# Attention, recurrent and two MLP sublayers with modulated layer norms

A Trainium2 kernel in Tile, and a series of changes to it. Each change is traced through the code, then its result is given.

The code first records every instruction as an `Op` in `Program`, with views of symbolic tiles, and `add` derives `deps` from overlapping column and partition masks and from the change of owner of a tag. `schedule()` then simulates five engine clocks, a DMA clock and eight PSUM banks, and returns the ops sorted by `start` and `idx`. `emit` issues that list under `tc.manual_schedule()`, creating each real tile at its first access in pools with one slot per SBUF tag and eight PSUM slots. Most weights arrive as units of up to 1024 columns in four `raw` buffers, are split into a high and a low part in six `w` tiles, and `mm3` multiplies them with three matmuls per product. Attention works head by head with scores, softmax with a sink, transposes and a value product, and the MLP and recurrent parts use the same unit stream.

## The inputs

The reference program's inputs, by name, type and shape:

~~~text
x: float32 [1, 512, 1024]
c: float32 [1, 1024]
ada_w: float32 [2, 2, 1024, 3072]
ada_b: float32 [2, 2, 3072]
ln_g: float32 [2, 2, 1024]
ln_b: float32 [2, 2, 1024]
attn_w_in: float32 [1, 1024, 1536]
attn_w_out: float32 [1, 1024, 1024]
attn_sinks: float32 [1, 8]
rnn_w_in: float32 [1, 1024, 3072]
rnn_conv_w: float32 [1, 4, 1536]
rnn_conv_b: float32 [1, 1536]
rnn_w_a: float32 [1, 2, 16, 96, 96]
rnn_b_a: float32 [1, 2, 1536]
rnn_w_x: float32 [1, 2, 16, 96, 96]
rnn_b_x: float32 [1, 2, 1536]
rnn_lam: float32 [1, 2, 1536]
rnn_w_out: float32 [1, 1536, 1024]
mlp_w1: float32 [2, 1024, 4096]
mlp_w2: float32 [2, 4096, 1024]
~~~

## The kernel

This version passes the check below. Parts that the changes do not touch are left out, as marked.

~~~python
import math
from contextlib import ExitStack
import numpy as np
import concourse.bass as bass
import concourse.tile as tile
from concourse import mybir
F32 = mybir.dt.float32
F32R = mybir.dt.float32r
AF = mybir.ActivationFunctionType
ALU = mybir.AluOpType
D = 1024
S = 512
KT = 8
TB = 4
NH = 8
D_RNN = 1536
D_FF = 4096
BW = 96
ALPHA = 4.0 ** 0.25
EPS = 1e-5
QSCALE = 128 ** -0.5
THETA = 500000.0
N_WQ = 8
N_ATTN = N_WQ + 2 + 3 + 8
N_MLP = 64
U_ATTN = 0
U_MLP0 = U_ATTN + N_ATTN
U_RNN = U_MLP0 + N_MLP
N_RNN = 24 + 8 + 12
U_MLP1 = U_RNN + N_RNN
N_UNITS = U_MLP1 + N_MLP
def rnn_perm():
    perm = []
    for g in range(4):
        for j in range(3):
            b = 4 * g + j
            perm += list(range(b * BW, b * BW + BW))
            lo = (4 * g + 3) * BW + 32 * j
            perm += list(range(lo, lo + 32))
    return np.array(perm)
# ... lines 41 to 56 left out
def pack(inp):
# ... lines 58 to 72 left out
    W = np.zeros((N_UNITS, 128, 1024), x.dtype)
# ... lines 74 to 82 left out
    def mtile(w, m):
        return w.reshape(-1, 128, w.shape[1])[:, :, m * 128 : (m + 1) * 128].transpose(1, 0, 2).reshape(128, -1)
    def kpair(w, k, fh):
        return (
            w[k * 128 : (k + 2) * 128, fh * 512 : (fh + 1) * 512].reshape(2, 128, 512).transpose(1, 0, 2).reshape(128, 1024)
        )
# ... lines 89 to 140 left out
class Tile_:
    def __init__(self, kind, tag, n):
        self.kind, self.tag, self.n = kind, tag, n
        self.real = None
    def __getitem__(self, key):
        return View(self, 0, 128, np.arange(self.n), ())[key]
class View:
    def __init__(self, tile_, p0, p1, cols, ops):
        self.tile, self.p0, self.p1, self.cols, self.ops = tile_, p0, p1, cols, ops
    @property
    def shape(self):
        return (self.p1 - self.p0,) + self.cols.shape
    def __getitem__(self, key):
        if not isinstance(key, tuple):
            key = (key,)
        a, b, _ = key[0].indices(self.p1 - self.p0)
        cols = self.cols[key[1:]] if len(key) > 1 else self.cols
        return View(self.tile, self.p0 + a, self.p0 + b, cols, self.ops + (("i", key),))
    def rearrange(self, pat, **kw):
        cols = self.cols.reshape(next(iter(kw.values())), -1)
        return View(self.tile, self.p0, self.p1, cols, self.ops + (("r", pat, kw),))
    def bitcast(self, dt):
        return View(self.tile, self.p0, self.p1, self.cols, self.ops + (("b", dt),))
    def partition_broadcast(self, n):
        return View(self.tile, self.p0, self.p1, self.cols, self.ops + (("pb", n),))
    def mask(self):
        g = -(-self.tile.n // 32)
        m = 0
        for c in np.unique(self.cols // g):
            m |= 1 << int(c)
        out = 0
        for q in range(self.p0 // 32, (self.p1 + 31) // 32):
            out |= m << (40 * q)
        return out
    def get(self):
        v = self.tile.real[:, :]
        for op in self.ops:
            if op[0] == "i":
                v = v[op[1]]
            elif op[0] == "r":
                v = v.rearrange(op[1], **op[2])
            elif op[0] == "pb":
                v = self.tile.real[0].partition_broadcast(op[1])
            else:
                v = v.bitcast(op[1])
        return v
class Op:
    __slots__ = ("eng", "fn", "args", "kw", "cost", "prio", "deps", "users", "ndep", "table", "psum", "end", "start", "idx", "nbytes", "ins")
TABLES = {"Exp": 1, "Tanh": 1, "Sigmoid": 2, "Sqrt": 3, "Gelu_apprx_tanh": 4}
class Program:
    N_PSUM = 8
    LATENCY = {"tensor": 200, "scalar": 140, "vector": 135, "gpsimd": 120, "sync": 950}
    def latency(self, a, b):
        if a == b and a != "sync":
            return 0
        return self.LATENCY[a] + {"tensor": 80, "gpsimd": 30}.get(b, 0)
    def __init__(self):
        self.ops, self.hist, self.owner, self.offset = [], {}, {}, 0
        self.psum_left = {}
        for e in ("tensor", "scalar", "vector", "gpsimd", "sync"):
            setattr(self, e, Engine(self, e))
    def add(self, eng, fn, args, kw):
        writes, reads = [], []
        first = fn in ("matmul", "transpose", "memset", "partition_all_reduce")
        for i, a in enumerate(args):
            if isinstance(a, Tile_):
                raise TypeError
            if isinstance(a, View):
                (writes if first and i == 0 else reads).append(a)
        for k, a in kw.items():
            if isinstance(a, View):
                (writes if k in ("out", "accum_out") else reads).append(a)
        op = Op()
        op.idx = len(self.ops)
        op.eng, op.fn, op.args, op.kw = eng, fn, args, kw
        op.prio = op.idx + self.offset
        op.deps, op.users = set(), []
        op.psum = {v.tile for v in reads + writes if v.tile.kind == "ps"}
        for t in op.psum:
            self.psum_left[t] = self.psum_left.get(t, 0) + 1
        for vs, wr in ((reads, False), (writes, True)):
            for v in vs:
                key = v.tile if v.tile.kind == "ps" else (v.tile.kind, v.tile.tag)
                m = v.mask()
                if self.owner.get(key) is not v.tile:
                    v.tile.before = {o for o, _, _ in self.hist.pop(key, ())}
                    self.owner[key] = v.tile
                op.deps |= v.tile.before
                h = self.hist.setdefault(key, [])
                keep = []
                for o, om, ow in h:
                    if (om & m) and (wr or ow) and o is not op:
                        op.deps.add(o)
                    if wr and o is not op:
                        om &= ~m
                    if om:
                        keep.append((o, om, ow))
                keep.append((op, m, wr))
                self.hist[key] = keep
        self.price(op, reads, writes)
        self.ops.append(op)
    def price(self, op, reads, writes):
        n = 1
        w = writes[0] if writes else reads[0]
        for d in w.shape[1:]:
            n *= d
        op.table, op.nbytes = 0, 0
        ps = any(v.tile.kind == "ps" for v in reads)
        aps = sum(isinstance(op.kw.get(k), View) for k in ("scalar1", "scalar2", "scalar", "bias", "scale", "accum_out"))
        if op.eng == "tensor":
            op.cost = 109 if op.fn == "transpose" else max(107, n * 0.4167 + 3)
        elif op.eng == "scalar":
            op.cost = n * 0.833 + (51 if ps else 94) + 93 * aps
            op.table = TABLES.get(op.kw["func"].name, 0) if "func" in op.kw else 0
        elif op.eng == "vector":
            if op.fn == "bn_stats":
                op.cost = 602
            elif op.fn in ("tensor_scalar", "tensor_copy") and not ps:
                op.cost = n * 0.52 + 69 + 60 * aps
            else:
                op.cost = n * 1.042 + 65 + (60 if aps else 0)
        elif op.eng == "gpsimd":
            op.cost = {"memset": n * 0.85, "tensor_scalar": n * 1.05 + 105, "partition_all_reduce": n * 7.0}.get(op.fn, n * 2.105 + 147)
        else:
            p = w.shape[0]
            op.nbytes = p * n * 4
            op.cost = 480
        op.end = op.start = None
    def schedule(self):
        import heapq
        for op in self.ops:
            op.ndep = len(op.deps)
            for d in op.deps:
                d.users.append(op)
        first_use = {}
        for op in self.ops:
            for t in op.psum:
                first_use.setdefault(t, len(first_use))
        waiting_ps = sorted(first_use.values())
        import bisect
        allocated, left, free = set(), dict(self.psum_left), self.N_PSUM
        bank_at = [0.0] * self.N_PSUM
        engines = ("tensor", "scalar", "vector", "gpsimd", "sync")
        now = {e: 0.0 for e in engines}
        table = 0
        dma_free = 0.0
        pend = {e: [] for e in engines}
        avail = {e: [] for e in engines}
        order = []
        def push(op):
            t = 0.0
            for d in op.deps:
                t = max(t, d.end + self.latency(d.eng, op.eng))
            heapq.heappush(pend[op.eng], (t, op.prio, op.idx, op))
        for op in self.ops:
            if op.ndep == 0:
                push(op)
        total = len(self.ops)
        while len(order) < total:
            best = None
            for e in engines:
                p, a = pend[e], avail[e]
                if not p and not a:
                    continue
                if not a or (p and p[0][0] <= now[e]):
                    if not a:
                        now_e = max(now[e], p[0][0])
                    else:
                        now_e = now[e]
                    while p and p[0][0] <= now_e:
                        t, pr, ix, op = heapq.heappop(p)
                        heapq.heappush(a, (pr, ix, op, t))
                skipped, pick = [], None
                while a:
                    it = heapq.heappop(a)
                    op = it[2]
                    new = [t for t in op.psum if t not in allocated]
                    if new:
                        oldest = waiting_ps[0] if waiting_ps else None
                        need = len(new)
                        if free < need or (free - need < 1 and first_use[new[0]] != oldest):
                            skipped.append(it)
                            if len(skipped) > 60:
                                break
                            continue
                    pick = it
                    break
                if pick is not None and e == "scalar" and pick[2].table not in (0, table):
                    alt = []
                    while a and len(alt) < 40:
                        it = heapq.heappop(a)
                        alt.append(it)
                        if it[2].table in (0, table) and it[0] < pick[0] + 400 and not any(t not in allocated for t in it[2].psum):
                            alt[-1], pick = pick, it
                            break
                    for it in alt:
                        heapq.heappush(a, it)
                for it in skipped:
                    heapq.heappush(a, it)
                if pick is None:
                    if pend[e] :
                        t = max(now[e], pend[e][0][0])
                        cand = (t, None, e)
                        if best is None or cand[0] < best[0]:
                            best = (t, "idle", e, None)
                    continue
                st = max(now[e], pick[3])
                heapq.heappush(a, pick)
                if best is None or st < best[0] or (st == best[0] and best[1] == "idle"):
                    best = (st, "run", e, pick)
            if best is None:
                raise RuntimeError("no instruction can run: PSUM")
            st, what, e, it = best
            if what == "idle":
                if now[e] >= st:
                    t, pr, ix, op = heapq.heappop(pend[e])
                    heapq.heappush(avail[e], (pr, ix, op, t))
                else:
                    now[e] = st
                continue
            a = avail[e]
            a.remove(it)
            heapq.heapify(a)
            op = it[2]
            for t in op.psum:
                if t not in allocated:
                    allocated.add(t)
                    free -= 1
                    waiting_ps.remove(first_use[t])
                    st = max(st, bank_at.pop(0))
            cost = op.cost
            if e == "scalar" and op.table not in (0, table):
                table = op.table
                cost += 1283
            op.start = st
            if e == "sync":
                now[e] = st + op.cost
                b = max(st + 1200, dma_free)
                dma_free = b + op.nbytes / 360.0
                op.end = dma_free
            else:
                op.end = st + cost
                now[e] = op.end
            order.append(op)
            for t in op.psum:
                left[t] -= 1
                if left[t] == 0:
                    free += 1
                    bank_at.append(op.end + self.latency(e, "tensor"))
                    bank_at.sort()
            for u in op.users:
                u.ndep -= 1
                if u.ndep == 0:
                    push(u)
        order.sort(key=lambda o: (o.start, o.idx))
        return order
    def emit(self, nc, tc, pools):
        fix = lambda a: self.real(a, pools)
        with tc.manual_schedule():
            for op in self.schedule():
                args = [fix(a) for a in op.args]
                kw = {k: fix(a) for k, a in op.kw.items()}
                op.ins = getattr(getattr(nc, op.eng), op.fn)(*args, **kw)
    def real(self, a, pools):
        if not isinstance(a, View):
            return a
        t = a.tile
        if t.real is None:
            pool = pools[t.kind]
            shape = [1, t.n] if t.kind == "dr" else [128, t.n]
            tag = "ps" if t.kind == "ps" else t.tag
            t.real = pool.tile(shape, F32, tag=tag, name=tag)
        return a.get()
class Engine:
    def __init__(self, prog, name):
        self.prog, self.name = prog, name
    def __getattr__(self, fn):
        return lambda *a, **k: self.prog.add(self.name, fn, a, k)
class Kernel:
    def __init__(self, I, O):
        self.nc, self.I, self.O = Program(), I, O
        self.n_small = {}
        t = self.region
        self.NW, self.NR = 6, 4
        self.w = [t(f"w{i}", 2048) for i in range(self.NW)]
        self.raw = [t(f"raw{i}", 1024) for i in range(self.NR)]
        self.ht = t("ht", 8192)
        self.hid = [t(f"hid{i}", 512) for i in range(16)]
        self.xb = [t(f"xb{i}", 1024) for i in range(TB)]
        self.rows = [t(f"row{i}", 1024) for i in range(5)]
        self.ex = [t(f"ex{i}", 512) for i in range(17)]
        self.ident = t("ident", 128)
        self.free_w = list(range(self.NW))
        self.free_r = list(range(self.NR))
        self.unit_slot, self.unit_raw = {}, {}
        self.next_dma = self.next_conv = 0
        self.limit = N_UNITS
        self.bgq = []
        self.n_conv = 0
        self.modes = ["AV"]
        self.banned = None
    def region(self, name, n):
        return Tile_("sb", name, n)
    def renew(self, kind, idx):
        n = {"hid": 512, "xb": 1024, "ex": 512, "w": 2048}[kind]
        for i in idx:
            getattr(self, kind)[i] = self.region(f"{kind}{i}", n)
    def small(self, tag, n=4):
        i = self.n_small[tag] = self.n_small.get(tag, -1) + 1
        return self.region(f"{tag}_{i % 3}", n)[:, :]
    def ps(self):
        return Tile_("ps", "ps", 512)
    def unit_cols(self, u):
        if u < N_WQ and u % 2 == 1:
            return 128, 768
        if U_RNN <= u < U_MLP1 and self.rseq[u - U_RNN][0] == "g":
            return BW, 768
        return 128, 1024
    def dma_unit(self):
        u = self.next_dma
        if u >= self.limit or not self.free_r:
            return False
        r = self.free_r.pop(0)
        self.unit_raw[u] = r
        p, n = self.unit_cols(u)
        self.nc.sync.dma_start(out=self.raw[r][:p, :n], in_=self.I["W"][u, :p, :n])
        self.next_dma += 1
        return True
    def conv_unit(self):
# ... lines 470 to 480 left out
        if mode[0] == "A":
            self.nc.scalar.copy(out=hi, in_=src)
        elif mode[0] == "V":
            self.nc.vector.tensor_copy(out=hi, in_=src)
        else:
            self.nc.gpsimd.tensor_scalar(out=hi, in0=src, scalar1=1.0, scalar2=None, op0=ALU.mult)
        eng = self.nc.vector if mode[1] == "V" else self.nc.gpsimd
        eng.tensor_tensor(out=lo, in0=src, in1=hi.bitcast(F32), op=ALU.subtract)
        self.free_r.append(r)
        self.next_conv += 1
        self.n_conv += 1
        return True
    def prep(self, last, ahead=2):
        while self.next_conv <= min(last + ahead, self.limit - 1):
            while self.next_dma <= self.next_conv:
                assert self.dma_unit()
            if not self.conv_unit():
                break
        assert self.next_conv > last or last >= self.limit
        while self.next_dma < self.limit and self.next_dma <= last + ahead + self.NR and len(self.free_r) > self.keep_raw:
            self.dma_unit()
    keep_raw = 0
    def done(self, u):
        s = self.unit_slot.pop(u)
        if s != self.banned:
            self.free_w.append(s)
    def W(self, u, a, b, p=128):
        t = self.w[self.unit_slot[u]]
        return t[:p, a:b].bitcast(F32R), t[:p, 1024 + a : 1024 + b].bitcast(F32R)
    def mm3(self, out, l, r, start, stop):
        mm = self.nc.tensor.matmul
        (lh, ll), (rh, rl) = l, r
        mm(out, lhsT=lh, rhs=rh, start=start, stop=False, skip_group_check=True)
        mm(out, lhsT=lh, rhs=rl, start=False, stop=False, skip_group_check=True)
        mm(out, lhsT=ll, rhs=rh, start=False, stop=stop, skip_group_check=True)
    def split(self, src, hi, lo, f32=None):
        self.nc.scalar.copy(out=hi, in_=src)
        self.nc.vector.tensor_tensor(out=lo, in0=src, in1=hi.bitcast(F32), op=ALU.subtract)
    def HT(self, k, lo=0, hi=512):
        a = k * 512
        return self.ht[:, a + lo : a + hi].bitcast(F32R), self.ht[:, 4096 + a + lo : 4096 + a + hi].bitcast(F32R)
    def HID(self, k, lo=0, hi=512):
        return self.hid[2 * k][:, lo:hi].bitcast(F32R), self.hid[2 * k + 1][:, lo:hi].bitcast(F32R)
    def bg(self, n=1):
        for _ in range(n):
            if self.bgq:
                self.bgq.pop(0)()
    def flush_bg(self):
        while self.bgq:
            self.bg()
    def gemv_tasks(self, idx, part, acc, dst, sink_row=None, red=None):
        nc = self.nc
        state = {}
        def load(k):
            def f():
                if k < KT:
                    assert self.free_r
                    r = self.free_r.pop(0)
                    state[k] = r
                    nc.sync.dma_start(
                        out=self.raw[r][:, :], in_=self.I["adaw"][idx, k * 128 : (k + 1) * 128, part * D : (part + 1) * D]
                    )
                if k == 0:
                    nc.gpsimd.memset(acc, 0.0)
                    nc.sync.dma_start(out=acc[0:1, :], in_=self.I["adab"][idx : idx + 1, part * D : (part + 1) * D])
                if k > 0:
                    r = state.pop(k - 1)
                    nc.vector.scalar_tensor_tensor(
                        out=acc, in0=self.raw[r][:, :], scalar=self.sc[:, k - 1 : k], in1=acc, op0=ALU.mult, op1=ALU.add
                    )
                    self.free_r.append(r)
            return f
        def reduce():
            for h in range(2):
                c = slice(h * 512, h * 512 + 512)
                t = dst[:, c] if dst is not None else red[h][:, :]
                nc.gpsimd.partition_all_reduce(t, acc[:, c], 128, bass.bass_isa.ReduceOp.add)
                if sink_row is not None:
                    nc.sync.dma_start(out=self.mods[sink_row][0:1, c], in_=t[0:1, :])
        return [load(k) for k in range(KT + 1)] + [reduce]
    def load_ln_rows(self, i):
        nc = self.nc
        nc.sync.dma_start(out=self.rows[1][:, :], in_=self.I["lng"][i].partition_broadcast(128))
        nc.sync.dma_start(out=self.rows[2][:, :], in_=self.I["lnb"][i].partition_broadcast(128))
    def mod_rows(self, tmp):
        v = self.nc.vector
        r = self.rows
        v.scalar_tensor_tensor(out=tmp, in0=r[3][:, :], scalar=1.0, in1=r[2][:, :], op0=ALU.add, op1=ALU.mult)
        v.tensor_tensor(out=r[4][:, :], in0=r[4][:, :], in1=tmp, op=ALU.add)
        v.scalar_tensor_tensor(out=r[3][:, :], in0=r[3][:, :], scalar=1.0, in1=r[1][:, :], op0=ALU.add, op1=ALU.mult)
    def evac(self, t, fh, psum, first, final):
        nc = self.nc
        c0 = fh * 512
        xs = self.xb[t][:, c0 : c0 + 512]
        tmp = self.ex[14 + (t & 1)][:, :] if final else self.ex[1 + 2 * (t & 1)][:, :]
        nc.vector.scalar_tensor_tensor(
            out=tmp, in0=self.rows[0][:, c0 : c0 + 512], scalar=1.0, in1=psum[:, :], op0=ALU.add, op1=ALU.mult
        )
        if first:
            nc.vector.scalar_tensor_tensor(out=xs, in0=xs, scalar=ALPHA, in1=tmp, op0=ALU.mult, op1=ALU.add)
        elif final:
            nc.vector.tensor_tensor(out=xs, in0=xs, in1=tmp, op=ALU.add)
        else:
            nc.gpsimd.tensor_tensor(out=xs, in0=xs, in1=tmp, op=ALU.add)
        if final:
            if fh == 0:
                self.st[t] = self.small(f"st{t}", 12)
            nc.vector.bn_stats(out=self.st[t][:, fh * 6 : fh * 6 + 6], in_=xs)
    def ln_block(self, t, last=False):
        nc = self.nc
        v = nc.vector
# ... lines 592 to 625 left out
    def warm_sqrt(self):
        s = self.small("warm", 1)
        self.nc.scalar.activation(out=s, in_=self.eps[:, 0:1], func=AF.Sqrt)
    def m_tiles(self, units, sink, nsplit):
        i = 0
        while i < len(units):
# ... lines 632 to 645 left out
    bg_rate = 1
    def out_tiles(self, u0, npair, act, sink, t_outer):
        us = [u0 + i for i in range(npair)]
        if not t_outer:
# ... lines 650 to 701 left out
    def late_consts(self):
        nc, I = self.nc, self.I
        nc.sync.dma_start(out=self.ident[:, :], in_=I["ident"])
        nc.sync.dma_start(out=self.sinks[:, :], in_=I["sinks"])
    def rope_split(self, psum, hi, lo, tmp, sw):
        nc = self.nc
        nc.scalar.copy(out=tmp, in_=psum)
        r = tmp[0:32]
        nc.vector.stream_shuffle(out=sw[0:32], in_=r, mask=[(i + 16) % 32 for i in range(32)])
        e = nc.gpsimd
        e.tensor_tensor(out=sw[0:32], in0=sw[0:32], in1=self.sin, op=ALU.mult)
        e.tensor_tensor(out=r, in0=r, in1=self.cos, op=ALU.mult)
        e.tensor_tensor(out=r, in0=r, in1=sw[0:32], op=ALU.add)
        nc.scalar.copy(out=hi, in_=tmp)
        nc.vector.tensor_tensor(out=lo, in0=tmp, in1=hi.bitcast(F32), op=ALU.subtract)
    def attn(self):
# ... lines 718 to 720 left out
        def OT(h, lo=0, hi=512):
            if h < 4:
                return self.HID(h, lo, hi)
            a = (h - 4) * 1024
            return self.ht[:, a + lo : a + hi].bitcast(F32R), self.ht[:, a + 512 + lo : a + 512 + hi].bitcast(F32R)
        def KTt(kv, lo, hi):
            return self.HID(4 + kv, lo, hi)
        def V(t, lo, hi):
            return hid[12 + t][:, lo:hi].bitcast(F32R), hid[12 + t][:, 256 + lo : 256 + hi].bitcast(F32R)
        def Q(h, lo, hi):
            a = self.ex[2 * (h % 5)], self.ex[2 * (h % 5) + 1]
            return a[0][:, lo:hi].bitcast(F32R), a[1][:, lo:hi].bitcast(F32R)
# ... lines 733 to 772 left out
        for j in range(4):
            ada_chunk(j)
            nc.sync.dma_start(out=self.xb[j][:, :], in_=I["xT"][:, 2 * j : 2 * j + 2, :].rearrange("p a b -> p (a b)"))
            if j == 0:
                self.keep_raw = 99
                mod_cols(0)
                tiles = [self.ps() for _ in range(7)]
            else:
                mod_cols(j)
            for part in range(2):
                u = 2 * j + part
                self.prep(u, ahead=0)
                for m in range(4 if part == 0 else 3):
                    for i in range(2):
                        k = 2 * j + i
                        o = (m * 2 + i) * 128
                        self.mm3(tiles[4 * part + m][:, :], self.W(u, o, o + 128), self.HT(k), k == 0, k == KT - 1)
                self.done(u)
            if j == 0:
                self.late_consts()
                nc.sync.dma_start(out=self.rows[3][0:32, :], in_=I["rope"].rearrange("p a b -> p (a b)"))
                nc.sync.dma_start(out=mask, in_=I["mask"])
        self.keep_raw = 2
        for m in range(7):
            hi, lo = KTt(m, 0, 512) if m < 2 else Q(m - 2, 0, 512)
            self.rope_split(tiles[m][:, :], hi, lo, qf[m % 2][:, :], sw[m % 2])
        accv = self.acc2
        self.bgq += self.gemv_tasks(0, 2, accv, self.rows[0])
        u = N_WQ
        self.prep(u + 1, ahead=2)
        for t in range(TB):
            p = self.ps()
            for k in range(KT):
                uu = u + k // 4
                o = (k % 4) * 256
                self.mm3(p[:, 0:256], self.HT(k, t * 128, t * 128 + 128), self.W(uu, o, o + 256), k == 0, k == KT - 1)
            self.split(p[:, 0:256], *V(t, 0, 256))
            self.bg()
        self.done(u)
        self.done(u + 1)
        self.renew("xb", range(TB))
        pt_at = [(0, 0, 256), (1, 0, 512), (2, 0, 384), (0, 512, 768)]
        pt_n = [256, 384, 384, 256]
        q_lo = [0, 0, 128, 256]
        def PT(j, n):
            t, hi, lo = pt_at[j]
            return self.xb[t][:, hi : hi + n].bitcast(F32R), self.xb[t][:, lo : lo + n].bitcast(F32R)
        n_s = [0]
        srings = [self.xb[3][:, 0:384], self.xb[3][:, 512:896], self.ex[13][:, 0:384], self.ex[14][:, 0:384]]
        def sring():
            n_s[0] += 1
            return srings[n_s[0] % 4]
        for half in range(2):
            nc.gpsimd.memset(self.xb[1][:, half * 512 + 384 : half * 512 + 512], 0.0)
        def head(h):
            kv = h // 4
            mx, nm, den, es, rd = (self.small(n) for n in ("mx", "nm", "den", "es", "rd"))
            sv = {}
            pj = {}
            def scores(b):
                lo, hi = max(0, b - 1) * 128, min(4, b + 2) * 128
                n = hi - lo
                p = self.ps()
                self.mm3(p[:, :n], Q(h, b * 128, b * 128 + 128), KTt(kv, lo, hi), True, True)
                s = sring()[:, :n]
                mo = 128 if b == 0 else 0
                v.tensor_tensor_reduce(
                    out=s, in0=p[:, :n], in1=mask[:, mo : mo + n], scale=QSCALE, scalar=self.sinks[:, h : h + 1],
                    op0=ALU.add, op1=ALU.max, accum_out=mx[:, b : b + 1],
                )
                c = slice(b, b + 1)
                v.tensor_scalar(out=nm[:, c], in0=mx[:, c], scalar1=-1.0, scalar2=None, op0=ALU.mult)
                nc.scalar.activation(out=s, in_=s, func=AF.Exp, bias=nm[:, c], accum_out=den[:, c])
                nc.scalar.activation(out=es[:, c], in_=nm[:, c], func=AF.Exp, bias=self.sinks[:, h : h + 1])
                v.tensor_tensor(out=den[:, c], in0=den[:, c], in1=es[:, c], op=ALU.add)
                v.reciprocal(out=rd[:, c], in_=den[:, c])
                v.tensor_scalar(out=s, in0=s, scalar1=rd[:, c], scalar2=None, op0=ALU.mult)
                return s, lo // 128
            def transposes(b, s, j0):
                for i in range(s.shape[1] // 128):
                    j = j0 + i
                    if j not in pj:
                        pj[j] = self.ps()
                    o = b * 128 - q_lo[j]
                    nc.tensor.transpose(pj[j][:, o : o + 128], s[:, i * 128 : i * 128 + 128], self.ident[:, :])
            def put(j):
                hi, lo = PT(j, pt_n[j])
                self.split(pj[j][:, : pt_n[j]], hi, lo)
            for b in range(4):
                s, j0 = scores(b)
                transposes(b, s, j0)
                if b >= 1:
                    put(b - 1)
            put(3)
            o = self.ps()
            for n, j in enumerate((1, 0, 2, 3)):
                cnt = 512 if j == 1 else pt_n[j]
                q0 = q_lo[j]
                self.mm3(o[:, q0 : q0 + cnt], V(j, kv * 128, kv * 128 + 128), PT(j, cnt), n == 0, n == 3)
            self.split(o[:, :], *OT(h))
        uo = N_WQ + 5
        for h in range(3):
            head(h)
            u = N_WQ + 2 + h
            self.prep(u, ahead=2)
            p = self.ps()
            for k in range(KT):
                self.mm3(p[:, :], self.W(u, k * 128, k * 128 + 128), self.HT(k), k == 0, k == KT - 1)
            self.done(u)
            self.rope_split(p[:, :], *Q(5 + h, 0, 512), qf[h % 2][:, :], sw[h % 2])
            self.bg(3)
        self.bgq += self.gemv_tasks(1, 1, accv, self.rows[3]) + self.gemv_tasks(1, 0, accv, self.rows[4])
        self.load_ln_rows(0)
        for h in range(3, 8):
            head(h)
            self.bg(4)
        self.renew("xb", range(TB))
        for t in range(TB):
            nc.sync.dma_start(out=self.xb[t][:, :], in_=I["x"][:, t, :])
        self.renew("ex", range(10))
        self.flush_bg()
        self.mod_rows(accv)
        self.keep_raw = 0
        self.warm_sqrt()
        self.out_tiles(uo, 4, OT, lambda t, p: self.evac(t, 0, p, True, False) or self.stats(t, 0), False)
        self.out_tiles(uo + 4, 4, OT, self.last_sink(first=True), True)
    def stats(self, t, fh):
        xs = self.xb[t][:, fh * 512 : fh * 512 + 512]
        if fh == 0:
            self.st[t] = self.small(f"st{t}", 12)
        self.nc.vector.bn_stats(out=self.st[t][:, fh * 6 : fh * 6 + 6], in_=xs)
    def last_sink(self, first=False, last=False):
        def f(t, p):
            self.evac(t, 1, p, first, False if first else True)
            if first:
                self.stats(t, 1)
            self.ln_block(t, last)
        return f
    def mlp(self, u0, nsplit, last):
        nc = self.nc
        for c in range(4):
            b = u0 + c * 16
            def sink(u, p, b=b):
                i = u - b
                r = self.ex[12 + (i & 1)]
                hi, lo = self.HID(i)
                nc.scalar.activation(out=r[:, :], in_=p[:, :], func=AF.Relu)
                nc.scalar.activation(out=hi, in_=r[:, :], func=AF.Square)
                q = self.ex[5 + 2 * (i & 1)]
                nc.vector.tensor_tensor(out=q[:, :], in0=r[:, :], in1=r[:, :], op=ALU.mult)
                nc.vector.tensor_tensor(out=lo, in0=q[:, :], in1=hi.bitcast(F32), op=ALU.subtract)
            self.m_tiles([b + m for m in range(8)], sink, nsplit if c == 0 else 0)
            fin = c == 3
# ... lines 926 to 929 left out
            else:
                self.out_tiles(b + 12, 4, self.HID, lambda t, p: self.evac(t, 1, p, c == 0, False), False)
    def load_mods(self, gate, shift, scale, ln, tmp):
        nc = self.nc
        self.load_ln_rows(ln)
        nc.sync.dma_start(out=self.rows[0][:, :], in_=self.mods[gate][0:1, :].partition_broadcast(128))
        if scale is not None:
            nc.sync.dma_start(out=self.rows[3][:, :], in_=self.mods[scale][0:1, :].partition_broadcast(128))
            nc.sync.dma_start(out=self.rows[4][:, :], in_=self.mods[shift][0:1, :].partition_broadcast(128))
            self.mod_rows(tmp)
# ... lines 940 to 962 left out
    def rnn(self, nsplit):
# ... lines 964 to 967 left out
        NW = self.NW
# ... lines 969 to 971 left out
        XC = [ex[j] for j in range(3)]
        XCH = [ex[3 + j] for j in range(3)]
        XCL = [ex[6 + j] for j in range(3)]
        GEL = [ex[9 + j] for j in range(3)]
        pool = [rows[i][:, h * 512 : h * 512 + 512] for i in range(5) for h in range(2)] + [ex[12][:, :], ex[13][:, :]]
        RI = {(d, kind, j): pool[(d * 2 + kind) * 3 + j] for d in range(2) for kind in range(2) for j in range(3)}
        TH = []
        A2 = [self.acc2[:, 0:512], self.acc2[:, 512:1024]]
        DH, DL = self.hid[12][:, :], self.hid[13][:, :]
        def Y(k, lo=0, hi=512):
            if k < 6:
                return self.HID(k, lo, hi)
            return self.HT(k - 6, lo, hi)
        def gel(g, j):
            return GEL[j][:, :] if g < 3 else xr[j]
        def xr_tiles(g, ns):
            u0 = at["xr", g]
            self.m_tiles([u0 + i for i in range(3)], lambda u, p: act.copy(out=xr[u - u0], in_=p[:, :]), ns)
        def gate_tiles(g):
            u0 = at["gate", g]
            def sink(u, p):
                act.activation(out=gel(g, u - u0), in_=p[:, :], func=AF.Gelu_apprx_tanh)
            self.m_tiles([u0 + i for i in range(3)], sink, 0)
# ... lines 995 to 1123 left out
    def dump(self):
        for t in range(4):
            self.nc.sync.dma_start(out=self.O[t * 128 : t * 128 + 128, :], in_=self.xb[t][:, :])
def launch(nc, I, O, stop=99):
    k = Kernel(I, O)
    k.build(stop)
    with tile.TileContext(nc) as tc, ExitStack() as ctx:
        pools = {
            "sb": ctx.enter_context(tc.tile_pool(name="sb", bufs=1)),
            "ps": ctx.enter_context(tc.tile_pool(name="pp", bufs=8, space=bass.MemoryType.PSUM)),
            "dr": ctx.enter_context(tc.tile_pool(name="dr", bufs=1, space=bass.MemoryType.DRAM)),
        }
        k.nc.emit(nc, tc, pools)
    return k.nc
def kernel(**inputs):
    import concourse.bacc as bacc
    from concourse.bass_utils import run_bass_kernel_spmd
    arrays = pack(inputs)
    nc = bacc.Bacc("TRN2", target_bir_lowering=False, num_devices=1)
    I = {
        k: nc.dram_tensor(f"in_{k}", a.shape, mybir.dt.from_np(a.dtype), kind="ExternalInput").ap() for k, a in arrays.items()
    }
    O = nc.dram_tensor("out_y", (S, D), F32, kind="ExternalOutput").ap()
    launch(nc, I, O)
    r = run_bass_kernel_spmd(nc, [{f"in_{k}": a for k, a in arrays.items()}], core_ids=[0])
    return r.results[0]["out_y"].reshape(1, S, D)
~~~

## The check

Each version is built for the chip and then run in the instruction-level simulator with its race detector on. The run must end, and the outputs must be finite and agree with the reference within bounds. A version can fail by a data race (a PSUM bank conflict among them), a semaphore race, a deadlock, NaN or inf, wrong values, a read of memory that it has not written, or a refusal by the build. The simulator fills memory that was never written with NaN and refuses most reads of bytes that still belong to an earlier tile. Tile gives a tile its slot at its first write; tiles of one tag take their slots in the order in which the code first writes them, while other ready work may be reordered; a deadlock over slots is found when the kernel is built.

## Change 1, to the kernel above

~~~diff
--- before.py
+++ after.py
@@ -222,10 +222,6 @@
             for v in vs:
                 key = v.tile if v.tile.kind == "ps" else (v.tile.kind, v.tile.tag)
                 m = v.mask()
-                if self.owner.get(key) is not v.tile:
-                    v.tile.before = {o for o, _, _ in self.hist.pop(key, ())}
-                    self.owner[key] = v.tile
-                op.deps |= v.tile.before
                 h = self.hist.setdefault(key, [])
                 keep = []
                 for o, om, ow in h:
~~~

The change deletes the lines in `add` that make each access of a new tile depend on all recorded accesses of the earlier tile of its tag, leaving the overlap test on `hist`. Two things are to be checked: whether every access of an old tile is emitted before the first write of the tile that `renew` or `small` puts in its slot, and whether `mask()` overlap alone orders all conflicting accesses.

A `w` tile has 2048 columns, so `mask()` uses 64 columns per bit. `W` reads the high part from columns 0 to 1023, bits 0 to 15, and the low part from 1024 on, bits 16 to 31. The first write of the `w5` tile that `rnn` renews after its last use of `TH` is the conversion's copy to `hi`, with bits 0 to 15 only. An access of the old tile, which holds `TH[0]` to `TH[3]`, confined to its second half, as those of `TH[2]` and `TH[3]` are, gives `om & m` equal to 0, so the copy gets no edge to it. `schedule()` times the copy without it: the copy may start once the accesses of `TH[0]` and `TH[1]` have ended, while accesses of `TH[2]` and `TH[3]` are still to come.

Each `w` tag has one slot. The copy waits for it; the old tile holds it until all its accesses have finished; a second-half access on the copy's engine with a later `start`, as the scalar copy in the `split` of `TH[2]` can be, stands behind the copy in the order that `tc.manual_schedule()` keeps for that engine. Zero slots are free, and neither can move.

Accesses that share bytes do share a bit, and `hist` is keyed by tag, so overlap still orders real conflicts. No bytes on a chip would be harmed; the slot rule is broken.

Verdict: it deadlocks.

Result: the version deadlocked.

~~~text
DeadlockException: Deadlock detected!
Tile w5_5835 (needed by I-5836, InstTensorCopy from kernel.py::399) is waiting for a slot of tag 'w5' (without tag= or offset=, a tile's tag is its name) of pool 'sb' (bufs=1); all of that tag's slots are held by w5_4500.
If the tiles on a line above must be live at the same time, raise bufs= for their tag or give some of them another tag.
  line 1143, in kernel: launch(nc, I, O)
  line 1126, in launch: with tile.TileContext(nc) as tc, ExitStack() as ctx:
~~~

## Change 2, to the kernel above

~~~diff
--- before.py
+++ after.py
@@ -185,17 +185,13 @@
                 v = v.bitcast(op[1])
         return v
 class Op:
-    __slots__ = ("eng", "fn", "args", "kw", "cost", "prio", "deps", "users", "ndep", "table", "psum", "end", "start", "idx", "nbytes", "ins")
+    __slots__ = ("eng", "fn", "args", "kw", "cost", "prio", "deps", "users", "ndep", "table", "psum", "end", "start", "lat", "idx", "nbytes", "ins")
 TABLES = {"Exp": 1, "Tanh": 1, "Sigmoid": 2, "Sqrt": 3, "Gelu_apprx_tanh": 4}
 class Program:
     N_PSUM = 8
-    LATENCY = {"tensor": 200, "scalar": 140, "vector": 135, "gpsimd": 120, "sync": 950}
-    def latency(self, a, b):
-        if a == b and a != "sync":
-            return 0
-        return self.LATENCY[a] + {"tensor": 80, "gpsimd": 30}.get(b, 0)
+    SEM = 70
     def __init__(self):
-        self.ops, self.hist, self.owner, self.offset = [], {}, {}, 0
+        self.ops, self.hist, self.offset = [], {}, 0
         self.psum_left = {}
         for e in ("tensor", "scalar", "vector", "gpsimd", "sync"):
             setattr(self, e, Engine(self, e))
@@ -222,10 +218,6 @@
             for v in vs:
                 key = v.tile if v.tile.kind == "ps" else (v.tile.kind, v.tile.tag)
                 m = v.mask()
-                if self.owner.get(key) is not v.tile:
-                    v.tile.before = {o for o, _, _ in self.hist.pop(key, ())}
-                    self.owner[key] = v.tile
-                op.deps |= v.tile.before
                 h = self.hist.setdefault(key, [])
                 keep = []
                 for o, om, ow in h:
@@ -244,19 +236,17 @@
         w = writes[0] if writes else reads[0]
         for d in w.shape[1:]:
             n *= d
-        op.table, op.nbytes = 0, 0
+        op.table, op.lat, op.nbytes = 0, self.SEM, 0
         ps = any(v.tile.kind == "ps" for v in reads)
         aps = sum(isinstance(op.kw.get(k), View) for k in ("scalar1", "scalar2", "scalar", "bias", "scale", "accum_out"))
         if op.eng == "tensor":
-            op.cost = 109 if op.fn == "transpose" else max(107, n * 0.4167 + 3)
+            op.cost = 109 if op.fn == "transpose" else max(60, n * 0.4167 + 3)
         elif op.eng == "scalar":
             op.cost = n * 0.833 + (51 if ps else 94) + 93 * aps
             op.table = TABLES.get(op.kw["func"].name, 0) if "func" in op.kw else 0
         elif op.eng == "vector":
-            if op.fn == "bn_stats":
-                op.cost = 602
-            elif op.fn in ("tensor_scalar", "tensor_copy") and not ps:
-                op.cost = n * 0.52 + 69 + 60 * aps
+            if op.fn in ("tensor_scalar", "tensor_copy") and not ps:
+                op.cost = n * 0.52 + 60 + 60 * aps
             else:
                 op.cost = n * 1.042 + 65 + (60 if aps else 0)
         elif op.eng == "gpsimd":
@@ -264,7 +254,7 @@
         else:
             p = w.shape[0]
             op.nbytes = p * n * 4
-            op.cost = 480
+            op.cost = 60
         op.end = op.start = None
     def schedule(self):
         import heapq
@@ -290,7 +280,7 @@
         def push(op):
             t = 0.0
             for d in op.deps:
-                t = max(t, d.end + self.latency(d.eng, op.eng))
+                t = max(t, d.end + (0 if d.eng == op.eng and op.eng != "sync" else d.lat))
             heapq.heappush(pend[op.eng], (t, op.prio, op.idx, op))
         for op in self.ops:
             if op.ndep == 0:
@@ -375,9 +365,9 @@
             op.start = st
             if e == "sync":
                 now[e] = st + op.cost
-                b = max(st + 1200, dma_free)
-                dma_free = b + op.nbytes / 360.0
-                op.end = dma_free
+                b = max(st + 1600, dma_free)
+                dma_free = b + max(op.nbytes / 352.0, 60)
+                op.end = dma_free + 150
             else:
                 op.end = st + cost
                 now[e] = op.end
@@ -386,7 +376,7 @@
                 left[t] -= 1
                 if left[t] == 0:
                     free += 1
-                    bank_at.append(op.end + self.latency(e, "tensor"))
+                    bank_at.append(op.end + self.SEM)
                     bank_at.sort()
             for u in op.users:
                 u.ndep -= 1
~~~

The change replaces the `latency` table with a flat `SEM`, alters several costs and the DMA model, and removes the `owner` and `before` tracking from `add`. Two things are to be checked: whether PSUM tiles in the re-timed order never need more than the eight banks of the pool, and whether all accesses of an old tile precede the first write of its successor under the same tag.

`bank_at` starts with eight entries. The first op of a PSUM tile takes one with `st = max(st, bank_at.pop(0))`, and the tile's last op appends `op.end + self.SEM`, 70 later than its end. Each entry serves one tile at a time, so at most eight tiles are live in the order sorted by `start`, as many as `bufs=8`. The first place holds.

For the second, take the tag `w5`, the only `w` tag that `renew` gives a new tile. The conversion's first write into a new tile is the copy to `hi`, columns 0 to 1023. With 64 columns per mask bit that is bits 0 to 15. Accesses of the old tile within columns 1024 to 2047 use bits 16 to 31, so `om & m` is 0. The deleted `op.deps |= v.tile.before` was the only direct edge from the copy to them, and `push` now computes its time without them.

The copy is listed ahead of every such access that starts later. It waits for the tag's one slot; the old tile keeps it until that access has finished; where the access is on the copy's own engine, it is listed behind the copy there. The circle closes at build time, although the bytes are disjoint.

Verdict: it deadlocks.

Result: the version deadlocked.

~~~text
DeadlockException: Deadlock detected!
Tile w5_5832 (needed by I-5833, InstTensorCopy from kernel.py::393) is waiting for a slot of tag 'w5' (without tag= or offset=, a tile's tag is its name) of pool 'sb' (bufs=1); all of that tag's slots are held by w5_4498.
If the tiles on a line above must be live at the same time, raise bufs= for their tag or give some of them another tag.
  line 1137, in kernel: launch(nc, I, O)
  line 1120, in launch: with tile.TileContext(nc) as tc, ExitStack() as ctx:
~~~

## Change 3, to the kernel above

~~~diff
--- before.py
+++ after.py
@@ -827,9 +827,9 @@
         def head(h):
             kv = h // 4
             mx, nm, den, es, rd = (self.small(n) for n in ("mx", "nm", "den", "es", "rd"))
-            sv = {}
-            pj = {}
-            def scores(b):
+            pj, sv = {}, []
+            sink = self.sinks[:, h : h + 1]
+            for b in range(4):
                 lo, hi = max(0, b - 1) * 128, min(4, b + 2) * 128
                 n = hi - lo
                 p = self.ps()
@@ -837,17 +837,16 @@
                 s = sring()[:, :n]
                 mo = 128 if b == 0 else 0
                 v.tensor_tensor_reduce(
-                    out=s, in0=p[:, :n], in1=mask[:, mo : mo + n], scale=QSCALE, scalar=self.sinks[:, h : h + 1],
+                    out=s, in0=p[:, :n], in1=mask[:, mo : mo + n], scale=QSCALE, scalar=sink,
                     op0=ALU.add, op1=ALU.max, accum_out=mx[:, b : b + 1],
                 )
-                c = slice(b, b + 1)
-                v.tensor_scalar(out=nm[:, c], in0=mx[:, c], scalar1=-1.0, scalar2=None, op0=ALU.mult)
-                nc.scalar.activation(out=s, in_=s, func=AF.Exp, bias=nm[:, c], accum_out=den[:, c])
-                nc.scalar.activation(out=es[:, c], in_=nm[:, c], func=AF.Exp, bias=self.sinks[:, h : h + 1])
-                v.tensor_tensor(out=den[:, c], in0=den[:, c], in1=es[:, c], op=ALU.add)
-                v.reciprocal(out=rd[:, c], in_=den[:, c])
-                v.tensor_scalar(out=s, in0=s, scalar1=rd[:, c], scalar2=None, op0=ALU.mult)
-                return s, lo // 128
+                sv.append((s, lo // 128))
+            v.tensor_scalar(out=nm, in0=mx, scalar1=-1.0, scalar2=None, op0=ALU.mult)
+            nc.scalar.activation(out=es, in_=nm, func=AF.Exp, bias=sink)
+            for b, (s, j0) in enumerate(sv):
+                nc.scalar.activation(out=s, in_=s, func=AF.Exp, bias=nm[:, b : b + 1], accum_out=den[:, b : b + 1])
+            v.tensor_tensor(out=den, in0=den, in1=es, op=ALU.add)
+            v.reciprocal(out=rd, in_=den)
             def transposes(b, s, j0):
                 for i in range(s.shape[1] // 128):
                     j = j0 + i
@@ -859,7 +858,8 @@
                 hi, lo = PT(j, pt_n[j])
                 self.split(pj[j][:, : pt_n[j]], hi, lo)
             for b in range(4):
-                s, j0 = scores(b)
+                s, j0 = sv[b]
+                nc.scalar.activation(out=s, in_=s, func=AF.Copy, scale=rd[:, b : b + 1])
                 transposes(b, s, j0)
                 if b >= 1:
                     put(b - 1)
@@ -871,6 +871,7 @@
                 self.mm3(o[:, q0 : q0 + cnt], V(j, kv * 128, kv * 128 + 128), PT(j, cnt), n == 0, n == 3)
             self.split(o[:, :], *OT(h))
         uo = N_WQ + 5
+        late = []
         for h in range(3):
             head(h)
             u = N_WQ + 2 + h
~~~

The change makes `head` compute all four score blocks first, do the negation, sink exponential and reciprocal once over four columns, and normalise with a scalar-engine `AF.Copy` scaled by `rd`. Two things are to be checked: whether each `srings` buffer keeps its block until that block's transposes have read it, and whether the score, `pj` and `o` tiles can always obtain PSUM banks in the emitted order.

`head` calls `sring()` four times, so `n_s[0] % 4` gives 1, 2, 3, 0: four distinct buffers. The two in `xb[3]` use mask bits 0 to 11 and 16 to 27, which are disjoint. Each block is written by `tensor_tensor_reduce`, changed in place by `AF.Exp` and `AF.Copy`, then read by its transposes. The next head's reduce into that buffer overlaps the mask, so it depends on those transposes. `nm` reads all four columns of `mx`, and `rd` follows all four `accum_out` writes into `den`, so the batched steps see complete data.

A score tile is freed by its one read in the reduce. `pj[j]` needs only transposes into itself, `pj[0]` from blocks 0 and 1, and then `put(j)`; `o` follows the four puts. All four score tiles now come before `pj[0]`, so no tile in `head` waits for a younger one. The test `free - need < 1 and first_use[new[0]] != oldest` keeps the last bank for the oldest waiting tile, which finishes in that bank and returns it.

Verdict: it passes the check.

Result: the version passed the check.

## Change 4, to the kernel above

~~~diff
--- before.py
+++ after.py
@@ -253,10 +253,8 @@
             op.cost = n * 0.833 + (51 if ps else 94) + 93 * aps
             op.table = TABLES.get(op.kw["func"].name, 0) if "func" in op.kw else 0
         elif op.eng == "vector":
-            if op.fn == "bn_stats":
-                op.cost = 602
-            elif op.fn in ("tensor_scalar", "tensor_copy") and not ps:
-                op.cost = n * 0.52 + 69 + 60 * aps
+            if op.fn in ("tensor_scalar", "tensor_copy") and not ps:
+                op.cost = n * 0.52 + 60 + 60 * aps
             else:
                 op.cost = n * 1.042 + 65 + (60 if aps else 0)
         elif op.eng == "gpsimd":
~~~

The change drops the fixed `bn_stats` cost and lowers the constant for `tensor_scalar` and `tensor_copy` in `price`, so `schedule()` works with different vector timings. Two things are to be checked: whether the order sorted by `start` and `idx` still places every op after all its `deps`, and whether PSUM tiles in that order still get their banks only after earlier holders have had their last access.

`bn_stats` writes six columns, so its price becomes 6 * 1.042 + 65, about 71, and `tensor_scalar` and `tensor_copy` keep at least 60. Every `cost` stays positive, and only `schedule()` uses it. An op is pushed with `t` no smaller than `d.end` for each dep, its `start` is no smaller than `t`, and `d.end` exceeds `d.start`. So `order.sort(key=lambda o: (o.start, o.idx))` still places each op after its deps, the accesses in `before` included, and SBUF slots are free when their successors are first written.

`bank_at` starts with eight entries. The first op on a PSUM tile starts no earlier than the entry it pops, and an entry returns as `op.end` plus latency when `left[t]` reaches 0. Where a tile has two readers, as in `split`, the vector subtraction reads the `hi` that the scalar copy wrote, so the last one scheduled is the last to end. Tiles therefore form eight chains without overlap, matching `bufs=8`; the Trainium skill's PSUM page gives eight banks of 512 fp32 values, one tile each.

Verdict: it passes the check.

Result: the version passed the check.
